# A change to a kernel

A Trainium2 kernel in Tile for eight cores. Each change is traced through the code before it is run; then its result is given, and at the end why.

## The inputs

From the reference program:

~~~python
D_MODEL = 1024
BATCH = 1
SEQ = 256
DEPTH = 2
GRID_W = 64
CTX_LEN = 256
NA_HEADS = 8
NA_HEAD_DIM = 64
NA_WIDTH = NA_HEADS * NA_HEAD_DIM
NA_KR_MAX = 8
NA_KC = 16
SC_WIDTH = D_MODEL - NA_WIDTH
SC_CONV_W = 3
IN_WIDTH = 3 * NA_WIDTH + 3 * SC_WIDTH
CONF_CONV_W = 31
N_EXPERTS = 16
N_GROUPS = 4
EXPERTS_PER_GROUP = N_EXPERTS // N_GROUPS
TOP_K = 2
EXPERT_FF = 512
N_EVEN = (DEPTH + 1) // 2
N_ODD = DEPTH // 2
EPS = 1e-6
kernel_name = "hybrid_natten_shortconv_conformer_grouped_moe_dit"
SPLITS = [NA_WIDTH, 2 * NA_WIDTH, 3 * NA_WIDTH, 3 * NA_WIDTH + SC_WIDTH, 3 * NA_WIDTH + 2 * SC_WIDTH]
_drawn_inputs = setup_float32
def setup_float32(seed: int = 0) -> dict:
    key = jax.random.key(0)
    ks = iter(jax.random.split(key, 32))
    nrm = lambda shape, s: jax.random.normal(next(ks), shape, jnp.float32) * s
    d = D_MODEL
    return {
        "x": nrm((BATCH, SEQ, d), 1.0),
        "c": nrm((BATCH, d), 1.0),
        "ctx": nrm((BATCH, CTX_LEN, d), 1.0),
        "c_ctx": nrm((d,), 1.0),
        "norm1_g": 1.0 + nrm((DEPTH, d), 0.02),
        "norm2_g": 1.0 + nrm((DEPTH, d), 0.02),
        "w_mod": nrm((DEPTH, d, 6 * d), 0.5 * d ** -0.5),
        "b_mod": nrm((DEPTH, 6 * d), 0.02),
        "na_w_in": nrm((N_EVEN, d, IN_WIDTH), d ** -0.5),
        "na_rpb": nrm((N_EVEN, NA_HEADS, 2 * NA_KR_MAX - 1, 2 * NA_KC - 1), 0.02),
        "sc_conv_w": nrm((N_EVEN, SC_CONV_W, SC_WIDTH), SC_CONV_W ** -0.5),
        "ab_w_out": nrm((N_EVEN, d, d), d ** -0.5),
        "cf_pw1_w": nrm((N_ODD, d, 2 * d), d ** -0.5),
        "cf_pw1_b": nrm((N_ODD, 2 * d), 0.02),
        "cf_dw_w": nrm((N_ODD, CONF_CONV_W, d), CONF_CONV_W ** -0.5),
        "cf_dw_b": nrm((N_ODD, d), 0.02),
        "cf_ln_g": 1.0 + nrm((N_ODD, d), 0.02),
        "cf_ln_b": nrm((N_ODD, d), 0.02),
        "cf_pw2_w": nrm((N_ODD, d, d), d ** -0.5),
        "cf_pw2_b": nrm((N_ODD, d), 0.02),
        "router_w": nrm((d, N_EXPERTS), d ** -0.5),
        "router_b": nrm((N_EXPERTS,), 0.01),
        "moe_w1": nrm((DEPTH, N_EXPERTS, d, EXPERT_FF), d ** -0.5),
        "moe_w3": nrm((DEPTH, N_EXPERTS, d, EXPERT_FF), d ** -0.5),
        "moe_w2": nrm((DEPTH, N_EXPERTS, EXPERT_FF, d), EXPERT_FF ** -0.5),
        "final_g": 1.0 + nrm((d,), 0.02),
    }
def setup_float32(seed=0):
    import zlib
    import numpy as np
    out = dict(_drawn_inputs(seed))
    spreads = {}
    factors = {'na_rpb': 64.0,
     'cf_pw1_b': 5.407,
     'cf_ln_g': 16.992,
     'cf_ln_b': 7.218,
     'cf_pw2_b': 13.894,
     'final_g': 8.093}
    for name, (base, spread) in spreads.items():
        noise = np.random.default_rng([zlib.crc32(name.encode()), seed]).standard_normal(out[name].shape)
        drawn = base * np.exp(spread * noise) if base else spread * noise
        out[name] = __import__('jax').numpy.asarray(drawn.astype(out[name].dtype))
    for name, factor in factors.items():
        out[name] = (out[name] * factor).astype(out[name].dtype)
    return out
def setup_inputs():
    return {k: jnp.asarray(v).astype(jnp.bfloat16) for k, v in setup_float32(0).items()}
~~~

## The kernel

This version passes the check below. Parts that the changes do not touch are left out, as marked.

~~~python
import numpy as np
import ml_dtypes
import concourse.bass as bass
from concourse import mybir
from concourse.expressions import smax, smin
BF = mybir.dt.bfloat16
F32 = mybir.dt.float32
I32 = mybir.dt.int32
ALU = mybir.AluOpType
AF = mybir.ActivationFunctionType
AX = mybir.AxisListType
RG = [list(range(8))]
EPS = 1e-6
D = 1024
CAP = 128
def input_shard_spec():
    a = ("core_a", "core_b", "hbm")
    return {
        "na_rpb": (None, a, None, None),
        "sc_conv_w": (None, None, a),
        "ab_w_out": (None, None, a),
        "cf_dw_w": (None, None, a),
        "cf_dw_b": (None, a),
        "cf_pw2_w": (None, None, a),
        "cf_pw2_b": (None, a),
    }
def host_consts():
    ident = np.eye(128, dtype=np.float32)
# ... lines 29 to 38 left out
    v01 = np.tile(valid, (2, 4))
    vneg = (v01 - 1.0) * 30000.0
    upper = upper + 1024.0 * ident
    iota = np.tile(np.arange(128, dtype=np.float32), (128, 1))
    bf = np.concatenate([ident, flip, upper, ones, v01, vneg, iota], axis=1)
    return bf.astype(ml_dtypes.bfloat16)
def kernel(tc, ins, outs):
    nc = tc.nc
    V, S, G, T, SP = nc.vector, nc.scalar, nc.gpsimd, nc.tensor, nc.sync
    pid = nc.partition_id()
    cbf_d = nc.inline_tensor(host_consts(), name="kconst_bf")
    with tc.sbuf_pool(name="sb", bufs=1) as p, tc.psum_pool(name="pa", bufs=4) as pa, \
            tc.psum_pool(name="pb", bufs=2) as pb, tc.psum_pool(name="pss", bufs=2) as pss:
        def bank(pool, tag, dt=F32):
            return pool.tile([128, 512 if dt == F32 else 1024], dt, name=tag + ("f" if dt == F32 else "h"), tag=tag)
        def A4(dt=F32):
            return bank(pa, "a", dt)
        def B2(dt=F32):
            return bank(pb, "b", dt)
        def SM(dt=F32):
            return bank(pss, "s", dt)
        shared = {"abR": "R1", "pay4R": "R1", "pay8R": "R1", "sq": "sq", "sq4": "sq", "sq5": "sq", "sq8": "sq",
                  "pay5R": "payR", "tg": "PT", "gcs": "rbc", "us": "sgm", "early_a": "w1_1", "early_b": "w3_1", "early_c": "w2_1"}
        def sb(shape, dt, name):
            base = name[2:] if name[:2] in ("M0", "M1", "O0", "O1") and name[2:] != "x1" else name
            return p.tile(shape, dt, name=name, tag=shared.get(base, base))
        def wait_for(dma, inst):
            tc.add_manual_dep(dma.ins, inst.ins.name, mybir.DependencyInfo(mybir.DependencyClass.Sync, mybir.DependencyReason.DATA), reason="load window")
# ... lines 67 to 81 left out
        S.dma_start(out=kb[:, 0:128], in_=cbf_d[:, 0:128])
        S.dma_start(out=ct[0:8, :], in_=ins["c"].rearrange("a (k d) -> (a k) d", d=128))
        S.dma_start(out=ct[8:16, :], in_=ins["c_ctx"].rearrange("(k d) -> k d", d=128))
        SP.dma_start(out=xin[:, 0:2, :], in_=ins["x"][0].rearrange("(i p) d -> p i d", p=128))
        SP.dma_start(out=wmA, in_=ins["w_mod"][0].rearrange("(k p) n -> p k n", p=128)[:, :, bass.ds(pid * 256, 256)])
        SP.dma_start(out=xin[:, 2:4, :], in_=ins["ctx"][0].rearrange("(i p) d -> p i d", p=128))
        pr1 = sb([128, 128], BF, "pr1")
        S.dma_start(out=pr1[0:16, :], in_=ins["norm1_g"].rearrange("l (k d) -> (l k) d", d=128))
        S.dma_start(out=pr1[16:32, :], in_=ins["norm2_g"].rearrange("l (k d) -> (l k) d", d=128))
        S.dma_start(out=pr1[32:128, :], in_=ins["b_mod"].rearrange("l (k d) -> (l k) d", d=128))
# ... lines 92 to 98 left out
        small = [(pr3[60:63, 64:128], ins["sc_conv_w"][0]), (pr3[28:44, 0:64], dw[0:31:2, 0:64]), (pr3[28:43, 64:128], dw[1:31:2, 0:64]),
                 (pr3[44:59, 0:64], dw[1:31:2, 64:128]), (pr3[44:60, 64:128], dw[0:31:2, 64:128]),
                 (pr3[0:8, :], ins["cf_ln_g"].rearrange("a (k d) -> (a k) d", d=128)), (pr3[8:16, :], ins["cf_ln_b"].rearrange("a (k d) -> (a k) d", d=128)),
                 (pr3[16:24, :], ins["final_g"].rearrange("(k d) -> k d", d=128)), (pr3[24:25, :], ins["cf_pw1_b"][0:1, bass.ds(pid * 128, 128)]),
                 (pr3[25:26, :], ins["cf_pw1_b"][0:1, bass.ds(pid * 128 + 1024, 128)]), (pr3[26:27, :], ins["cf_dw_b"][0:1, :]), (pr3[27:28, :], ins["cf_pw2_b"][0:1, :])]
        small += [(rwo[:], ins["router_w"][bass.ds(pid * 128, 128), :]), (rbr[:], ins["router_b"].rearrange("(a e) -> a e", a=1))]
        for o, i_ in small[0:6]:
            G.dma_start(out=o, in_=i_)
# ... lines 107 to 116 left out
        def load_projections(gate):
            for s in (0, 1, 2, 4, 5, 3):
                d = SP.dma_start(out=win[:, :, s, :], in_=ins["na_w_in"][0].rearrange("(k p) n -> p k n", p=128)[:, :, bass.ds(s * 512 + pid * 64, 64)])
                wait_for(d, gate)
            SP.dma_start(out=kb[:, 128:1152], in_=cbf_d[:, 128:1152])
            rp = ins["na_rpb"][0, 0, 0, 0:1]
            for t in range(2):
                for rr in range(2):
                    r = 2 * t + rr
                    ap = bass.AP(tensor=rp.tensor, offset=(7 - r) * 31 - 48, ap=[[1, 64], [31, 4], [1, 64]])
                    SP.dma_start(out=braw[rr * 64:rr * 64 + 64, t, :].rearrange("p (a b) -> p a b", a=4), in_=ap)
            wmb = ins["w_mod"][0].rearrange("(k p) n -> p k n", p=128)
            big = [(wmB[:, h * 4:h * 4 + 4], wmb[:, h * 4:h * 4 + 4, bass.ds(pid * 512 + 2048, 512)]) for h in range(2)]
            big += [(wout[0:64], ins["ab_w_out"][0][0:512].rearrange("(k p) n -> p k n", p=64)), (wout[64:128], ins["ab_w_out"][0][512:1024].rearrange("(k p) n -> p k n", p=64))]
            for o, i_ in big:
                SP.dma_start(out=o, in_=i_)
            SP.dma_start(out=rw[:], in_=ins["router_w"].rearrange("(k p) e -> p k e", p=128))
        moe_w = {}
        def weight(nm, l):
            if (nm, l) not in moe_w:
                moe_w[nm, l] = sb([128, 2, 4, 1024] if nm == "w2" else [128, 2, 8, 512], BF, f"{nm}_{l}")
            return moe_w[nm, l]
        wmC = sb([128, 8, 768], BF, "wmC")
        pw1 = sb([128, 8, 256], BF, "pw1")
        pw2 = sb([128, 8, 128], BF, "pw2")
        def ex(name, l, e):
            t = ins[name][l]
            return t[bass.ds(pid + 8 * e, 1)].rearrange("a r n -> (a r) n").rearrange("(k p) n -> p k n", p=128)
        def up_chunk(l, e, hf, j):
            sn = ("w1", "w3")[j]
            nm = "moe_" + sn
            return lambda: SP.dma_start(out=weight(sn, l)[:, e, :, hf * 256:hf * 256 + 256], in_=ex(nm, l, e)[:, :, hf * 256:hf * 256 + 256])
        def dn_chunk(l, e, n):
            return lambda: SP.dma_start(out=weight("w2", l)[:, e, :, n * 512:n * 512 + 512], in_=ex("moe_w2", l, e)[:, :, n * 512:n * 512 + 512])
        def moe_chunks(l):
            return [up_chunk(l, e, hf, j) for e in range(2) for hf in range(2) for j in range(2)] + [dn_chunk(l, e, n) for e in range(2) for n in range(2)]
        wm1 = ins["w_mod"][1].rearrange("(k p) n -> p k n", p=128)
        pwv = ins["cf_pw1_w"][0].rearrange("(k p) n -> p k n", p=128)
        c_mod1 = lambda: SP.dma_start(out=wmC[:, :, 0:256], in_=wm1[:, :, bass.ds(pid * 256, 256)])
        c_mod2 = [(lambda h: lambda: SP.dma_start(out=wmC[:, h * 4:h * 4 + 4, 256:768], in_=wm1[:, h * 4:h * 4 + 4, bass.ds(pid * 512 + 2048, 512)]))(h) for h in range(2)]
        c_pw1 = [(lambda h: lambda: SP.dma_start(out=pw1[:, :, h * 128:h * 128 + 128], in_=pwv[:, :, bass.ds(pid * 128 + h * 1024, 128)]))(h) for h in (1, 0)]
        c_pw2 = lambda: SP.dma_start(out=pw2[:], in_=ins["cf_pw2_w"][0].rearrange("(k p) n -> p k n", p=128))
        m0, m1c = moe_chunks(0), moe_chunks(1)
        plan = [m0[0:2], m0[2:4], m0[4:12] + [c_mod1] + c_pw1, c_mod2[:1], c_mod2[1:] + [c_pw2] + m1c[0:3], m1c[3:5], m1c[5:7], m1c[7:], []]
        def window(i, inst):
            for f in plan[i]:
                d = f()
                if inst is not None:
                    wait_for(d, inst)
        ident = kb[:, 0:128]
        flip = kb[:, 128:256]
        upper = kb[:, 256:384]
        onesb = kb[:, 384:512]
        v01 = kb[:, 512:768]
        vneg = kb[:, 768:1024]
        iota = iota2 = kb[:, 1024:1152]
        kf = sb([128, 128], F32, "kf")
        V.tensor_copy(kf[:], ident)
        identf = kf[:]
        id2 = sb([128, 64], BF, "id2")
        V.tensor_tensor(id2[:], ident[:, 0:64], ident[:, 64:128], op=ALU.add)
        epst = sb([128, 1], F32, "epst")
        V.memset(epst[:], EPS)
        def exchange(pairs, pattern, mode, stream=None):
            with tc.collective(replica_groups=RG, shared_outs=[d for d, _ in pairs], sems=len(pairs), stream=stream) as cc:
                incs = [cc.remote_dma_broadcast_einops(d, s_, remote_sem=sem, **{mode: pattern}) for (d, s_), sem in zip(pairs, cc.sems)]
                for (d, _), sem, inc in zip(pairs, cc.sems, incs):
                    cc.wait_inc(sem, inc, acquire=[d])
        def allgather(*pairs, stream=None):
            exchange(pairs, "R p f -> S p R f", "repeat", stream)
        def alltoall(*pairs):
            exchange(pairs, "R p S f -> S p R f", "rearrange")
        gates, hooks = {}, {}
        def follow(inst, prev):
            tc.add_manual_dep(inst.ins, prev.ins.name, mybir.DependencyInfo(mybir.DependencyClass.NoSync, mybir.DependencyReason.SCHED_ONLY), reason="issue order")
            return inst
        def table(name, after):
            follow(S.preload_act_table_set(name), after)
        LNEXP, SILU = "natural_log_exp_and_others", "silu_and_others"
        def rstd_of(ss, n, name, scale=1.0 / D):
            ln = sb([128, n], F32, name + "_ln")
            S.activation(ln[:], ss, AF.Ln, bias=epst[:], scale=scale)
            rs = sb([128, n], F32, name + "_rs")
            hooks["exp"] = S.activation(rs[:], ln[:], AF.Exp, scale=-0.5)
            return rs
        def warm(n, prev, dst, cols=512):
            for _ in range(n):
                m = T.matmul(dst[:, 0:cols], zer[:, 0:128], zer[:, 0:cols], start=True, stop=True)
                if prev is not None:
                    follow(m, prev)
            return m
        wt = A4()
        warm(7, None, wt)
        ctp = SM(BF)
        ctt = T.transpose(ctp[:, 0:16], ct[:], ident[0:16, 0:16])
        cte = sb([128, 16], F32, "cte")
        hooks["cte"] = S.activation(cte[:], ctp[:, 0:16], AF.Exp, scale=-1.0)
        V.tensor_scalar(cte[:], cte[:], 1e30, 1.0, op0=ALU.min, op1=ALU.add)
        V.reciprocal(cte[:], cte[:])
        sT = sb([128, 8, 2], BF, "sT")
        hooks["sT"] = V.tensor_tensor(sT[:].rearrange("p k v -> p v k"), ctp[:, 0:16].rearrange("p (v k) -> p v k", v=2), cte[:].rearrange("p (v k) -> p v k", v=2), op=ALU.mult)
        def modmm(w, nb, v, name, c0=0, stream=None, prev=None, prevc=None):
            ps = SM()
            for b in range(nb):
                for k in range(8):
                    mm = T.matmul(ps[:, b * v:b * v + v], w[:, k, c0 + b * 128:c0 + b * 128 + 128], sT[:, k, 0:v], start=(k == 0), stop=(k == 7))
                    if prev is not None:
                        follow(mm, prev)
            hooks["gemv"] = mm
            loc = sb([128, nb * v], F32, name + "_l")
            gates[name] = V.tensor_copy(loc[:], ps[:, 0:nb * v])
            if prevc is not None:
                follow(gates[name], prevc)
            al = sb([128, 8, nb * v], F32, name + "_a")
            allgather((al[:], loc[:]), stream=stream)
# ... lines 232 to 237 left out
        window(0, None)
        qkx, qkc = B2(), B2()
        prp = SM(BF)
        lprp = follow(T.transpose(prp[:, 0:128], pr1[:], ident), warm(3, hooks["gemv"], qkx))
        prm = sb([128, 128], F32, "prm")
        prmc = S.copy(prm[:], prp[:, 0:128])
        def g1n(l):
            return prm[:, l * 8:l * 8 + 8]
        def g2n(l):
            return prm[:, 16 + l * 8:24 + l * 8]
        def bm(l, c):
            return prm[:, 32 + l * 48 + c * 8:40 + l * 48 + c * 8]
        ssx = sb([128, 4], F32, "ssx")
        def square(i, prev):
            if i % 2 == 0:
                q = S.activation(xn[:, i, :], xin[:, i, :], AF.Square, accum_out=ssx[:, i:i + 1])
            else:
                q = V.scalar_tensor_tensor(xn[:, i, :], xin[:, i, :], 1.0, xin[:, i, :], op0=ALU.mult, op1=ALU.mult, accum_out=ssx[:, i:i + 1])
            return follow(q, prev)
        def normx(i, prev):
            return follow(V.tensor_scalar(xn[:, i, :], xin[:, i, :], rsx[i // 2][:, i % 2:i % 2 + 1], None, op0=ALU.mult), prev)
# ... lines 259 to 276 left out
        def pe(inst):
            nonlocal ordered
            if ordered is not None:
                follow(inst, ordered)
            ordered = inst
            return inst
# ... lines 283 to 321 left out
        follow(V.tensor_tensor(bmask, braw, v01.unsqueeze(1).to_broadcast([128, 2, 256]), op=ALU.mult), kx)
        V.tensor_tensor(bmask, bmask, vneg.unsqueeze(1).to_broadcast([128, 2, 256]), op=ALU.add)
# ... lines 324 to 355 left out
        PT = sb([128, 4, 256], BF, "PT")
        def normalise(t):
            V.reciprocal(rsums[t][:], rsums[t][:])
            V.tensor_scalar(prob[:, t], prob[:, t], rsums[t][:], None, op0=ALU.mult)
            pt = A4(BF)
            for kt in range(4):
                last = T.transpose(pt[:, kt * 128:kt * 128 + 128], prob[:, t, kt * 128:kt * 128 + 128], ident)
            return pt, last
# ... lines 364 to 387 left out
        def biased(m, l, c, name):
            t = sb([128, 8], F32, name)
            V.tensor_tensor(t[:], m, bm(l, c), op=ALU.add)
            return t
        def own(t, name, prev=None):
            o = sb([128, 1], F32, name)
            c = V.tensor_copy(o[:], t[:, bass.ds(pid, 1)])
            if prev is not None:
                follow(c, prev)
            return o
        def scaled(m, l, c, g, name):
            t = biased(m, l, c, name)
            V.scalar_tensor_tensor(t[:], t[:], 1.0, g, op0=ALU.add, op1=ALU.mult)
            return t
# ... lines 402 to 410 left out
        def layer_consts(l, m, prev=None):
            n = f"L{l}"
            d = dict()
            def seq(inst):
                if d.get("last") is not None:
                    follow(inst, d["last"])
                d["last"] = inst
            d["last"] = prev
            def bias(c, nm):
                t = sb([128, 8], F32, nm)
                seq(V.tensor_tensor(t[:], m[:, (c - 2) * 8:(c - 2) * 8 + 8], bm(l, c), op=ALU.add))
                return t
            def pick(t, nm):
                o = sb([128, 1], F32, nm)
                seq(V.tensor_copy(o[:], t[:, bass.ds(pid, 1)]))
                return o
# ... lines 427 to 433 left out
            seq(V.tensor_scalar(d["arw"][:], rwf[:], d["A2o"][:], None, op0=ALU.mult))
            d["g2o"] = pick(g2, n + "g2o")
            shh = sb([128, 8], BF, n + "shh")
            seq(V.tensor_copy(shh[:], d["sh2"][:]))
            def token_bias(prev_pe, prev_v):
                cp = SM()
                for k in range(8):
                    mm = T.matmul(cp[:, 0:16], shh[:, k:k + 1].to_broadcast([128, 128]), rw[:, k, :], start=(k == 0), stop=(k == 7))
                    if prev_pe is not None:
                        follow(mm, prev_pe)
                ctok = sb([128, 16], F32, n + "ctok")
                c = V.tensor_copy(ctok[:], cp[:, 0:16])
                if prev_v is not None:
                    follow(c, prev_v)
                d["ctok"], d["gate"] = ctok, c
            d["token_bias"] = token_bias
            return d
        dj = sb([128, 32, 64], BF, "dj")
        def diagonals(a, b, prev):
            for j in range(a, b):
                follow(V.tensor_scalar(dj[:, j, :], id2[:], pm3[:, 28 + j:29 + j], None, op0=ALU.mult), prev)
        def out_stage(l, yps, res, d, win_i):
            n = f"O{l}"
            x1 = sb([128, 256], F32, n + "x1")
            xa = sb([128, 256], BF, n + "xa")
            sq = sb([128, 256], BF, n + "sq")
            for t in range(2):
                c = slice(t * 128, t * 128 + 128)
                V.scalar_tensor_tensor(x1[:, c], yps[t], d["g1o"][:], res[:, c], op0=ALU.mult, op1=ALU.add)
                S.activation(sq[:, c], x1[:, c], AF.Square)
                V.tensor_scalar(xa[:, c], x1[:, c], d["A2o"][:], None, op0=ALU.mult)
# ... lines 465 to 471 left out
            for i in range(2):
                ltr = T.transpose(tp[:, i * 128:i * 128 + 128], xa[:, i * 128:i * 128 + 128], ident)
            d["token_bias"](ltr, stc)
            d["ltr"] = ltr
            pay = sb([128, 256], BF, n + "pay")
            rdy = S.copy(pay[:], tp[:, 0:256])
            stR = sb([128, 8, 34], F32, n + "stR")
            payR = sb([128, 8, 256], BF, n + "payR")
            allgather((stR[:], st[:]), (payR[:], pay[:]))
            window(win_i, d["gate"])
            return x1, payR, stR
        def moe(l, payR, stR, d, res, win_i, mid=None):
            n = f"M{l}"
            first = A4()
            warm(16 if l == 0 else 24, d["ltr"], first)
            red = sb([128, 2, 17], F32, n + "red")
            V.reduce_sum(red[:].rearrange("p a b -> p (a b)"), stR[:].rearrange("p r f -> p f r"), axis=AX.X)
            rs = rstd_of(red[:, :, 16], 2, n + "rs")
            lg = sb([128, 2, 16], F32, n + "lg")
            for i in range(2):
                V.scalar_tensor_tensor(lg[:, i], red[:, i, 0:16], rs[:, i:i + 1], d["ctok"][:], op0=ALU.mult, op1=ALU.add)
            sc = sb([128, 2, 16], F32, n + "sc")
            table(SILU, S.activation(sc[:], lg[:], AF.Exp, scale=-1.0))
            V.tensor_scalar(sc[:], sc[:], 1e30, 1.0, op0=ALU.min, op1=ALU.add)
            V.reciprocal(sc[:], sc[:])
            sel = sb([128, 2, 16], F32, n + "sel")
            V.tensor_tensor(sel[:], sc[:], rb[:].unsqueeze(1).to_broadcast([128, 2, 16]), op=ALU.add)
            P = sb([128, 2, 4, 4, 4], F32, n + "P")
            for i in range(2):
                V.tensor_tensor(P[:, i], sc[:, i].rearrange("p (g e) -> p g e", g=4).unsqueeze(2).to_broadcast([128, 4, 4, 4]), rbx[:], op=ALU.add)
            V.tensor_tensor(P[:].rearrange("p i g a b -> p (i g a) b"), P[:].rearrange("p i g a b -> p (i g a) b"),
                            sel[:].rearrange("p i e -> p (i e)").unsqueeze(2).to_broadcast([128, 32, 4]), op=ALU.add)
            rm = sb([128, 2, 16], F32, n + "rm")
            V.reduce_max(rm[:].rearrange("p i e -> p (i e)"), P[:].rearrange("p i g a b -> p (i g a) b"), axis=AX.X)
            gm = sb([128, 2], F32, n + "gm")
            V.reduce_max(gm[:], rm[:], axis=AX.X)
            mask = sb([128, 2, 16], F32, n + "mask")
            V.tensor_tensor(mask[:], rm[:], gm[:].unsqueeze(2).to_broadcast([128, 2, 16]), op=ALU.is_ge)
            mko = sb([128, 2, 2], BF, n + "mko")
            V.tensor_copy(mko[:].unsqueeze(3), mask[:].rearrange("p i (h r) -> p i h r", h=2)[:, :, :, bass.ds(pid, 1)])
            mkb = sb([128, 2, 16], BF, n + "mkb")
            V.tensor_copy(mkb[:], mask[:])
            pp = SM()
            T.matmul(pp[:, 0:2], upper, mko[:, 0, :], start=True, stop=True)
            T.matmul(pp[:, 2:4], upper, mko[:, 1, :], start=True, stop=False)
            T.matmul(pp[:, 2:4], onesb, mko[:, 0, :], start=False, stop=True)
            T.matmul(pp[:, 4:6], onesb, mko[:, 0, :], start=True, stop=False)
            lpp = T.matmul(pp[:, 4:6], onesb, mko[:, 1, :], start=False, stop=True)
            cp = SM()
            for i in range(2):
                lcp = follow(T.matmul(cp[:, 0:16], onesb, mkb[:, i], start=(i == 0), stop=(i == 1)), lpp)
            warm(3, lcp, first)
            ci = sb([1, 2], I32, n + "ci")
            pos = sb([128, 2, 2], F32, n + "pos")
            V.tensor_scalar(pos[:].rearrange("p i e -> p (i e)"), pp[:, 0:4], -1024.0, None, op0=ALU.add)
            sg = sb([128, 2, 2, 128], BF, n + "sg")
            for e in range(2):
                for i in range(2):
                    lsg = V.tensor_scalar(sg[:, i, e], iota, pos[:, i, e:e + 1], rs[:, i:i + 1], op0=ALU.is_equal, op1=ALU.mult)
            V.tensor_scalar(ci[:], pp[0:1, 4:6], 16.0, 128.0, op0=ALU.max, op1=ALU.min)
            top = sb([1, 1], I32, n + "top")
            follow(V.reduce_max(top[:], cp[0:1, 0:16], axis=AX.X), lsg)
            hg = sb([128, 2, 8, 128], BF, n + "hg")
            shape = [T.shape_register(2 * l + e) for e in range(2)]
            act = sb([128, 2, 4, 128], BF, n + "act")
            yc = sb([128, 2, 1024], BF, n + "yc")
            def gather(e):
                for kk in range(2):
                    ps = first if e + kk == 0 else A4()
                    for k4 in range(4):
                        for i in range(2):
                            lastg = T.matmul(ps[:, k4 * 128:k4 * 128 + 128], payR[:, kk * 4 + k4, i * 128:i * 128 + 128], sg[:, i, e], start=(i == 0), stop=(i == 1))
                    if kk == 0:
                        hooks["hg"] = V.tensor_tensor(hg[:, e, 0:4], ps[:].rearrange("p (a b) -> p a b", a=4), d["sh2"][:, 0:4].unsqueeze(2).to_broadcast([128, 4, 128]), op=ALU.add)
                    else:
                        for k4 in range(4):
                            k = 4 + k4
                            S.activation(hg[:, e, k], ps[:, k4 * 128:k4 * 128 + 128], AF.Identity, bias=d["sh2"][:, k:k + 1])
                return lastg
            def up(e, hf):
                ps = A4()
                for f in range(2):
                    for (w, o) in ((weight("w1", l), 0), (weight("w3", l), 256)):
                        for k in range(8):
                            fo = (hf * 2 + f) * 128
                            o_, m_ = ps[:, o + f * 128:o + f * 128 + 128], hg[:, e, k]
                            if k > 0:
                                o_, m_ = o_.shape_from_register(shape[e]), m_.shape_from_register(shape[e])
                            mm = T.matmul(o_, w[:, e, k, fo:fo + 128], m_, start=(k == 0), stop=(k == 7))
                            follow(mm, ms)
                si = sb([128, 256], F32, n + f"si{hf}")
                last = S.activation(si[:], ps[:, 0:256], AF.Silu)
                prod = V.tensor_tensor(act[:, e, hf * 2:hf * 2 + 2].rearrange("p a b -> p (a b)"), si[:], ps[:, 256:512], op=ALU.mult)
                hooks["prod"] = prod
                return last
            lastg = gather(0)
            if l == 0:
                diagonals(0, 12, hooks["hg"])
            cnt = [T.value_load(ci[0:1, e:e + 1], min_val=16, max_val=128) for e in range(2)]
            ms = T.move_shape(shape, [[(1, c)] for c in cnt])
            follow(ms, lastg)
            up(0, 0)
            gather(1)
            hg1 = hooks["hg"]
            up(0, 1)
            up(1, 0)
            last = up(1, 1)
            table(LNEXP, last)
            if l == 0:
                diagonals(12, 20, hooks["prod"])
            ws = sb([128, 2, 16], F32, n + "ws")
            V.tensor_tensor(ws[:], mask[:], sc[:], op=ALU.mult)
            wsum = sb([128, 2], F32, n + "wsum")
            V.reduce_sum(wsum[:], ws[:], axis=AX.X)
            V.reciprocal(wsum[:], wsum[:])
            gt = sb([128, 2, 2], F32, n + "gt")
            V.tensor_tensor(gt[:].unsqueeze(3), ws[:].rearrange("p i (h r) -> p i h r", h=2)[:, :, :, bass.ds(pid, 1)],
                            wsum[:].unsqueeze(2).unsqueeze(3).to_broadcast([128, 2, 2, 1]), op=ALU.mult)
            gs = sb([128, 2, 2, 128], BF, n + "gs")
            gtp = B2(BF)
            for i in range(2):
                for e in range(2):
                    g_ = V.tensor_scalar(gs[:, i, e], iota, pos[:, i, e:e + 1], gt[:, i, e:e + 1], op0=ALU.is_equal, op1=ALU.mult)
                    follow(g_, hg1)
                    T.transpose(gtp[:, e * 256 + i * 128:e * 256 + i * 128 + 128], gs[:, i, e], ident)
            gT = sb([128, 2, 256], BF, n + "gT")
            V.tensor_copy(gT[:].rearrange("p e t -> p (e t)"), gtp[:, 0:512])
            for e in range(2):
                for nn in range(2):
                    ps = A4()
                    for f in range(4):
                        lastd = T.matmul(ps[:], act[:, e, f], weight("w2", l)[:, e, f, nn * 512:nn * 512 + 512], start=(f == 0), stop=(f == 3))
                    if e == 1 and nn == 1:
                        S.copy(yc[:, e, 512:800], ps[:, 0:288])
                        V.tensor_copy(yc[:, e, 800:1024], ps[:, 288:512])
                    elif nn == 0:
                        S.copy(yc[:, e, 0:512], ps[:])
                    else:
                        ycv = V.tensor_copy(yc[:, e, 512:1024], ps[:])
                        if l == 0:
                            diagonals(20, 32, ycv)
                if e == 1 and mid is not None:
                    mid(lastd)
            def second_pass(sums):
                V.tensor_scalar(pos[:], pos[:], -float(CAP), None, op0=ALU.add)
                tp2 = A4(BF)
                for i in range(2):
                    for e in range(2):
                        V.tensor_scalar(sg[:, i, e], iota2, pos[:, i, e:e + 1], rs[:, i:i + 1], op0=ALU.is_equal, op1=ALU.mult)
                        V.tensor_scalar(gs[:, i, e], iota2, pos[:, i, e:e + 1], gt[:, i, e:e + 1], op0=ALU.is_equal, op1=ALU.mult)
                        T.transpose(tp2[:, e * 256 + i * 128:e * 256 + i * 128 + 128], gs[:, i, e], ident)
                V.tensor_copy(gT[:].rearrange("p e t -> p (e t)"), tp2[:, 0:512])
                for kk in range(4):
                    pg = A4()
                    for k2 in range(2):
                        for i in range(2):
                            T.matmul(pg[:, k2 * 256:k2 * 256 + 256], payR[:, kk * 2 + k2, i * 128:i * 128 + 128], sg[:, i].rearrange("p e s -> p (e s)"), start=(i == 0), stop=(i == 1))
                    for k2 in range(2):
                        k = kk * 2 + k2
                        V.tensor_scalar(hg[:, :, k], pg[:, k2 * 256:k2 * 256 + 256].rearrange("p (e s) -> p e s", e=2), d["sh2"][:, k:k + 1], None, op0=ALU.add)
                for e in range(2):
                    p1, p3 = A4(), A4()
                    for k in range(8):
                        T.matmul(p1[:], hg[:, e, k], weight("w1", l)[:, e, k], start=(k == 0), stop=(k == 7))
                    for k in range(8):
                        T.matmul(p3[:], hg[:, e, k], weight("w3", l)[:, e, k], start=(k == 0), stop=(k == 7))
                    for hf in range(2):
                        c = slice(hf * 256, hf * 256 + 256)
                        si = sb([128, 256], F32, n + f"si{hf}")
                        lsi = S.activation(si[:], p1[:, c], AF.Silu)
                        V.tensor_tensor(yc[:, e, c], si[:], p3[:, c], op=ALU.mult)
                    pt = A4(BF)
                    for f in range(4):
                        T.transpose(pt[:, f * 128:f * 128 + 128], yc[:, e, f * 128:f * 128 + 128], ident)
                    V.tensor_copy(act[:, e].rearrange("p f s -> p (f s)"), pt[:, 0:512])
                    for nn in range(2):
                        pd = A4()
                        for f in range(4):
                            T.matmul(pd[:], act[:, e, f], weight("w2", l)[:, e, f, nn * 512:nn * 512 + 512], start=(f == 0), stop=(f == 3))
                        V.tensor_copy(yc[:, e, nn * 512:nn * 512 + 512], pd[:])
                table(LNEXP, lsi)
                for kk in range(4):
                    pd = A4()
                    for k2 in range(2):
                        k = kk * 2 + k2
                        for e in range(2):
                            T.matmul(pd[:, k2 * 256:k2 * 256 + 256], yc[:, e, k * 128:k * 128 + 128], gT[:, e], start=(e == 0), stop=(e == 1))
                    for t in range(2):
                        V.tensor_copy(a2i[t][:, kk * 2:kk * 2 + 2], pd[:].rearrange("p (k t c) -> p k t c", k=2, t=2)[:, :, t])
                alltoall((hg[:, 0], a2i[0][:]), (hg[:, 1], a2i[1][:]))
                for r in range(8):
                    T.matmul(sums, ident, hg[:, :, r], start=(r == 0), stop=(r == 7))
                V.scalar_tensor_tensor(res[:], sums, d["g2o"][:], res[:], op0=ALU.mult, op1=ALU.add)
            a2i = [sb([128, 8, 128], BF, n + f"a2i{t}") for t in range(2)]
            a2o = [sb([128, 8, 128], BF, n + f"a2o{t}") for t in range(2)]
            for t in range(2):
                for kk in range(2):
                    ps = A4()
                    for k4 in range(4):
                        k = kk * 4 + k4
                        for e in range(2):
                            lsc = T.matmul(ps[:, k4 * 128:k4 * 128 + 128], yc[:, e, k * 128:k * 128 + 128], gT[:, e, t * 128:t * 128 + 128], start=(e == 0), stop=(e == 1))
                    o = a2i[t][:, kk * 4:kk * 4 + 4].rearrange("p a b -> p (a b)")
                    S.copy(o[:, 0:288], ps[:, 0:288])
                    rdy = V.tensor_copy(o[:, 288:512], ps[:, 288:512])
            alltoall((a2o[0][:], a2i[0][:]), (a2o[1][:], a2i[1][:]))
            window(win_i, rdy)
            sums = [B2(), B2()]
            warm(3, lsc, sums[0])
            most = nc.values_load(top[0:1, 0:1], min_val=0, max_val=256)
            with tc.If(most > CAP, preferred_fallthrough_block=False):
                second_pass(sums[0][:, 128:384])
            for t in range(2):
                for r in range(8):
                    T.matmul(sums[t][:, 0:128], ident, a2o[t][:, r, :], start=(r == 0), stop=(r == 7))
            return [sums[t][:, 0:128] for t in range(2)]
        def chan_sum(dst, src):
            for i in range(2):
                m = T.matmul(dst[:, i:i + 1], src[:, i * 128:i * 128 + 128], onesb[:, 0:1], start=True, stop=True)
            return m
        lay0 = layer_consts(0, modB[:].rearrange("p r b -> p (r b)"), p2)
        yps = [B2(), B2()]
        for t in range(2):
            for k in range(8):
                T.matmul(yps[t][:, 0:128], wout[:, k, :], abR[:, t, k, :], start=(k == 0), stop=(k == 7))
        x1, payR, stR = out_stage(0, [y[:, 0:128] for y in yps], xres[:], lay0, 2)
        c1 = {}
        def early_mod(prev):
            m = modmm(wmC, 2, 1, "modC1", stream="mod", prev=prev)
            m = m[:].rearrange("p r b -> p (r b)")
            c1["sh1b"] = biased(m[:, 0:8], 1, 0, "sh1b")
            c1["A1b"] = scaled(m[:, 8:16], 1, 1, g1n(1), "A1b")
            c1["A1bo"] = own(c1["A1b"], "A1bo")
        m0s = moe(0, payR, stR, lay0, x1, 3, early_mod)
        sh1b, A1bo = c1["sh1b"], c1["A1bo"]
        fgo = own(fg, "fgo", hooks["prod"])
# ... lines 708 to 715 left out
        for t in range(2):
            c = slice(t * 128, t * 128 + 128)
            V.scalar_tensor_tensor(x2[:, c], m0s[t], lay0["g2o"][:], x1[:, c], op0=ALU.mult, op1=ALU.add)
            V.tensor_scalar(pay4[:, t], x2[:, c], A1bo[:], None, op0=ALU.mult)
            S.activation(sq[:, c], x2[:, c], AF.Square)
# ... lines 721 to 733 left out
        ss4 = sb([128, 2], F32, "ss4")
        V.reduce_sum(ss4[:], st4R[:].rearrange("p r f -> p f r"), axis=AX.X)
        rs4 = rstd_of(ss4[:], 2, "rs4")
        pag = [B2() for _ in range(2)]
        def bcast(v, dst):
            for i in range(2):
                m = T.matmul(dst[:, i * 128:i * 128 + 128], v[:, i:i + 1].to_broadcast([128, 128]), identf, start=True, stop=True)
            return m
        def pw1mm(h):
            for k in range(8):
                last = T.matmul(pag[h][:, 0:256].rearrange("p (t c) -> p t c", t=2), pw1[:, k, h * 128:h * 128 + 128], pay4R[:, :, k], start=(k == 0), stop=(k == 7))
            return last
# ... lines 746 to 757 left out
        V.scalar_tensor_tensor(uw[0:64, 0, 15:271], tg[0:64, 0], cab[0:64, 0:1], sgm[0:64], op0=ALU.add, op1=ALU.mult)
        table(LNEXP, S.copy(uw[64:128, 0, 14:270], uw[0:64, 0, 15:271]))
        V.scalar_tensor_tensor(uw[64:128, 1, 15:271], tg[64:128, 0], cab[64:128, 0:1], sgm[64:128], op0=ALU.add, op1=ALU.mult)
        lastu = V.tensor_copy(uw[0:64, 1, 14:270], uw[64:128, 1, 15:271])
        modC2 = modmm(wmC, 4, 1, "modC2", c0=256, stream="mod", prev=lastp, prevc=lastu)
        cv = B2()
        warm(3, lastp, cv)
        for j in range(16):
# ... lines 766 to 772 left out
        chan_sum(lp5[:, 0:2], vb)
        yps1 = [B2(), B2()]
        warm(5, chan_sum(lp5[:, 2:4], sq5), yps1[0])
        st5 = sb([128, 4], F32, "st5")
# ... lines 777 to 826 left out
            V.scalar_tensor_tensor(x4[:, t], m1s[i], lay1["g2o"][:], x3[:, t], op0=ALU.mult, op1=ALU.add)
# ... lines 828 to 846 left out
~~~

## The check

Each version is built for the chip and then run in the instruction-level simulator with its race detector on. The run must end, and the outputs must be finite and agree with the reference within bounds. A version can fail by a data race, a semaphore race, a deadlock, NaN or inf, wrong values, a read of memory that it has not written, or a refusal by the build. The simulator fills memory that was never written with NaN and refuses most reads of bytes that still belong to an earlier tile. Tile gives a tile its slot at its first write; tiles of one tag take their slots in the order in which the code first writes them, while other ready work may be reordered; a deadlock over slots is found when the kernel is built.

## Change 1, to the kernel above

~~~diff
--- before.py
+++ after.py
@@ -157,7 +157,7 @@
         c_pw1 = [(lambda h: lambda: SP.dma_start(out=pw1[:, :, h * 128:h * 128 + 128], in_=pwv[:, :, bass.ds(pid * 128 + h * 1024, 128)]))(h) for h in (1, 0)]
         c_pw2 = lambda: SP.dma_start(out=pw2[:], in_=ins["cf_pw2_w"][0].rearrange("(k p) n -> p k n", p=128))
         m0, m1c = moe_chunks(0), moe_chunks(1)
-        plan = [m0[0:2], m0[2:4], m0[4:12] + [c_mod1] + c_pw1, c_mod2[:1], c_mod2[1:] + [c_pw2] + m1c[0:3], m1c[3:5], m1c[5:7], m1c[7:], []]
+        plan = [m0[0:2], m0[2:4], m0[4:12] + [c_mod1] + c_pw1, c_mod2[:1], c_mod2[1:] + [c_pw2] + m1c[0:3], m1c[3:5], m1c[5:6], m1c[6:], []]
         def window(i, inst):
             for f in plan[i]:
                 d = f()
@@ -522,19 +522,87 @@
                 lcp = follow(T.matmul(cp[:, 0:16], onesb, mkb[:, i], start=(i == 0), stop=(i == 1)), lpp)
             warm(3, lcp, first)
             ci = sb([1, 2], I32, n + "ci")
+            top = sb([1, 1], I32, n + "top")
             pos = sb([128, 2, 2], F32, n + "pos")
             V.tensor_scalar(pos[:].rearrange("p i e -> p (i e)"), pp[:, 0:4], -1024.0, None, op0=ALU.add)
             sg = sb([128, 2, 2, 128], BF, n + "sg")
+            lci = V.tensor_scalar(ci[:], pp[0:1, 4:6], 16.0, 128.0, op0=ALU.max, op1=ALU.min)
+            ltop = follow(V.reduce_max(top[:], cp[0:1, 0:16], axis=AX.X), lci)
             for e in range(2):
                 for i in range(2):
-                    lsg = V.tensor_scalar(sg[:, i, e], iota, pos[:, i, e:e + 1], rs[:, i:i + 1], op0=ALU.is_equal, op1=ALU.mult)
-            V.tensor_scalar(ci[:], pp[0:1, 4:6], 16.0, 128.0, op0=ALU.max, op1=ALU.min)
-            top = sb([1, 1], I32, n + "top")
-            follow(V.reduce_max(top[:], cp[0:1, 0:16], axis=AX.X), lsg)
+                    lsg = follow(V.tensor_scalar(sg[:, i, e], iota, pos[:, i, e:e + 1], rs[:, i:i + 1], op0=ALU.is_equal, op1=ALU.mult), ltop)
+            ws = sb([128, 2, 16], F32, n + "ws")
+            follow(V.tensor_tensor(ws[:], mask[:], sc[:], op=ALU.mult), lsg)
+            wsum = sb([128, 2], F32, n + "wsum")
+            V.reduce_sum(wsum[:], ws[:], axis=AX.X)
+            V.reciprocal(wsum[:], wsum[:])
+            gt = sb([128, 2, 2], F32, n + "gt")
+            V.tensor_tensor(gt[:].unsqueeze(3), ws[:].rearrange("p i (h r) -> p i h r", h=2)[:, :, :, bass.ds(pid, 1)],
+                            wsum[:].unsqueeze(2).unsqueeze(3).to_broadcast([128, 2, 2, 1]), op=ALU.mult)
             hg = sb([128, 2, 8, 128], BF, n + "hg")
-            shape = [T.shape_register(2 * l + e) for e in range(2)]
             act = sb([128, 2, 4, 128], BF, n + "act")
             yc = sb([128, 2, 1024], BF, n + "yc")
+            gs = sb([128, 2, 2, 128], BF, n + "gs")
+            gT = sb([128, 2, 256], BF, n + "gT")
+            a2i = [sb([128, 8, 128], BF, n + f"a2i{t}") for t in range(2)]
+            a2o = [sb([128, 8, 128], BF, n + f"a2o{t}") for t in range(2)]
+            def second_pass():
+                sg2 = a2o[0][:, 0:4].rearrange("p (i e) s -> p i e s", i=2)
+                gs2 = a2o[0][:, 4:8].rearrange("p (i e) s -> p i e s", i=2)
+                pos2 = sb([128, 2, 2], F32, n + "pos2")
+                V.tensor_scalar(pos2[:], pos[:], -float(CAP), None, op0=ALU.add)
+                tp2 = A4(BF)
+                for i in range(2):
+                    for e in range(2):
+                        V.tensor_scalar(sg2[:, i, e], iota2, pos2[:, i, e:e + 1], rs[:, i:i + 1], op0=ALU.is_equal, op1=ALU.mult)
+                        V.tensor_scalar(gs2[:, i, e], iota2, pos2[:, i, e:e + 1], gt[:, i, e:e + 1], op0=ALU.is_equal, op1=ALU.mult)
+                        T.transpose(tp2[:, e * 256 + i * 128:e * 256 + i * 128 + 128], gs2[:, i, e], ident)
+                V.tensor_copy(gT[:].rearrange("p e t -> p (e t)"), tp2[:, 0:512])
+                for kk in range(4):
+                    pg = A4()
+                    for k2 in range(2):
+                        for i in range(2):
+                            T.matmul(pg[:, k2 * 256:k2 * 256 + 256], payR[:, kk * 2 + k2, i * 128:i * 128 + 128], sg2[:, i].rearrange("p e s -> p (e s)"), start=(i == 0), stop=(i == 1))
+                    for k2 in range(2):
+                        k = kk * 2 + k2
+                        V.tensor_scalar(hg[:, :, k], pg[:, k2 * 256:k2 * 256 + 256].rearrange("p (e s) -> p e s", e=2), d["sh2"][:, k:k + 1], None, op0=ALU.add)
+                for e in range(2):
+                    p1, p3 = A4(), A4()
+                    for k in range(8):
+                        T.matmul(p1[:], hg[:, e, k], weight("w1", l)[:, e, k], start=(k == 0), stop=(k == 7))
+                    for k in range(8):
+                        T.matmul(p3[:], hg[:, e, k], weight("w3", l)[:, e, k], start=(k == 0), stop=(k == 7))
+                    for hf in range(2):
+                        c = slice(hf * 256, hf * 256 + 256)
+                        si = sb([128, 256], F32, n + f"si{hf}")
+                        S.activation(si[:], p1[:, c], AF.Silu)
+                        V.tensor_tensor(yc[:, e, c], si[:], p3[:, c], op=ALU.mult)
+                    pt = A4(BF)
+                    for f in range(4):
+                        T.transpose(pt[:, f * 128:f * 128 + 128], yc[:, e, f * 128:f * 128 + 128], ident)
+                    V.tensor_copy(act[:, e].rearrange("p f s -> p (f s)"), pt[:, 0:512])
+                    for nn in range(2):
+                        pd = A4()
+                        for f in range(4):
+                            T.matmul(pd[:], act[:, e, f], weight("w2", l)[:, e, f, nn * 512:nn * 512 + 512], start=(f == 0), stop=(f == 3))
+                        V.tensor_copy(yc[:, e, nn * 512:nn * 512 + 512], pd[:])
+                for kk in range(4):
+                    pd = A4()
+                    for k2 in range(2):
+                        k = kk * 2 + k2
+                        for e in range(2):
+                            T.matmul(pd[:, k2 * 256:k2 * 256 + 256], yc[:, e, k * 128:k * 128 + 128], gT[:, e], start=(e == 0), stop=(e == 1))
+                    for t in range(2):
+                        V.tensor_copy(a2i[t][:, kk * 2:kk * 2 + 2], pd[:].rearrange("p (k t c) -> p k t c", k=2, t=2)[:, :, t])
+                alltoall((hg[:, 0], a2i[0][:]), (hg[:, 1], a2i[1][:]))
+                part = A4()
+                for r in range(8):
+                    T.matmul(part[:, 0:256], ident, hg[:, :, r], start=(r == 0), stop=(r == 7))
+                V.scalar_tensor_tensor(res[:], part[:, 0:256], d["g2o"][:], res[:], op0=ALU.mult, op1=ALU.add)
+            most = nc.values_load(top[0:1, 0:1], min_val=0, max_val=256)
+            with tc.If(most > CAP, preferred_fallthrough_block=False):
+                second_pass()
+            shape = [T.shape_register(2 * l + e) for e in range(2)]
             def gather(e):
                 for kk in range(2):
                     ps = first if e + kk == 0 else A4()
@@ -579,22 +647,12 @@
             table(LNEXP, last)
             if l == 0:
                 diagonals(12, 20, hooks["prod"])
-            ws = sb([128, 2, 16], F32, n + "ws")
-            V.tensor_tensor(ws[:], mask[:], sc[:], op=ALU.mult)
-            wsum = sb([128, 2], F32, n + "wsum")
-            V.reduce_sum(wsum[:], ws[:], axis=AX.X)
-            V.reciprocal(wsum[:], wsum[:])
-            gt = sb([128, 2, 2], F32, n + "gt")
-            V.tensor_tensor(gt[:].unsqueeze(3), ws[:].rearrange("p i (h r) -> p i h r", h=2)[:, :, :, bass.ds(pid, 1)],
-                            wsum[:].unsqueeze(2).unsqueeze(3).to_broadcast([128, 2, 2, 1]), op=ALU.mult)
-            gs = sb([128, 2, 2, 128], BF, n + "gs")
             gtp = B2(BF)
             for i in range(2):
                 for e in range(2):
                     g_ = V.tensor_scalar(gs[:, i, e], iota, pos[:, i, e:e + 1], gt[:, i, e:e + 1], op0=ALU.is_equal, op1=ALU.mult)
                     follow(g_, hg1)
                     T.transpose(gtp[:, e * 256 + i * 128:e * 256 + i * 128 + 128], gs[:, i, e], ident)
-            gT = sb([128, 2, 256], BF, n + "gT")
             V.tensor_copy(gT[:].rearrange("p e t -> p (e t)"), gtp[:, 0:512])
             for e in range(2):
                 for nn in range(2):
@@ -612,58 +670,6 @@
                             diagonals(20, 32, ycv)
                 if e == 1 and mid is not None:
                     mid(lastd)
-            def second_pass(sums):
-                V.tensor_scalar(pos[:], pos[:], -float(CAP), None, op0=ALU.add)
-                tp2 = A4(BF)
-                for i in range(2):
-                    for e in range(2):
-                        V.tensor_scalar(sg[:, i, e], iota2, pos[:, i, e:e + 1], rs[:, i:i + 1], op0=ALU.is_equal, op1=ALU.mult)
-                        V.tensor_scalar(gs[:, i, e], iota2, pos[:, i, e:e + 1], gt[:, i, e:e + 1], op0=ALU.is_equal, op1=ALU.mult)
-                        T.transpose(tp2[:, e * 256 + i * 128:e * 256 + i * 128 + 128], gs[:, i, e], ident)
-                V.tensor_copy(gT[:].rearrange("p e t -> p (e t)"), tp2[:, 0:512])
-                for kk in range(4):
-                    pg = A4()
-                    for k2 in range(2):
-                        for i in range(2):
-                            T.matmul(pg[:, k2 * 256:k2 * 256 + 256], payR[:, kk * 2 + k2, i * 128:i * 128 + 128], sg[:, i].rearrange("p e s -> p (e s)"), start=(i == 0), stop=(i == 1))
-                    for k2 in range(2):
-                        k = kk * 2 + k2
-                        V.tensor_scalar(hg[:, :, k], pg[:, k2 * 256:k2 * 256 + 256].rearrange("p (e s) -> p e s", e=2), d["sh2"][:, k:k + 1], None, op0=ALU.add)
-                for e in range(2):
-                    p1, p3 = A4(), A4()
-                    for k in range(8):
-                        T.matmul(p1[:], hg[:, e, k], weight("w1", l)[:, e, k], start=(k == 0), stop=(k == 7))
-                    for k in range(8):
-                        T.matmul(p3[:], hg[:, e, k], weight("w3", l)[:, e, k], start=(k == 0), stop=(k == 7))
-                    for hf in range(2):
-                        c = slice(hf * 256, hf * 256 + 256)
-                        si = sb([128, 256], F32, n + f"si{hf}")
-                        lsi = S.activation(si[:], p1[:, c], AF.Silu)
-                        V.tensor_tensor(yc[:, e, c], si[:], p3[:, c], op=ALU.mult)
-                    pt = A4(BF)
-                    for f in range(4):
-                        T.transpose(pt[:, f * 128:f * 128 + 128], yc[:, e, f * 128:f * 128 + 128], ident)
-                    V.tensor_copy(act[:, e].rearrange("p f s -> p (f s)"), pt[:, 0:512])
-                    for nn in range(2):
-                        pd = A4()
-                        for f in range(4):
-                            T.matmul(pd[:], act[:, e, f], weight("w2", l)[:, e, f, nn * 512:nn * 512 + 512], start=(f == 0), stop=(f == 3))
-                        V.tensor_copy(yc[:, e, nn * 512:nn * 512 + 512], pd[:])
-                table(LNEXP, lsi)
-                for kk in range(4):
-                    pd = A4()
-                    for k2 in range(2):
-                        k = kk * 2 + k2
-                        for e in range(2):
-                            T.matmul(pd[:, k2 * 256:k2 * 256 + 256], yc[:, e, k * 128:k * 128 + 128], gT[:, e], start=(e == 0), stop=(e == 1))
-                    for t in range(2):
-                        V.tensor_copy(a2i[t][:, kk * 2:kk * 2 + 2], pd[:].rearrange("p (k t c) -> p k t c", k=2, t=2)[:, :, t])
-                alltoall((hg[:, 0], a2i[0][:]), (hg[:, 1], a2i[1][:]))
-                for r in range(8):
-                    T.matmul(sums, ident, hg[:, :, r], start=(r == 0), stop=(r == 7))
-                V.scalar_tensor_tensor(res[:], sums, d["g2o"][:], res[:], op0=ALU.mult, op1=ALU.add)
-            a2i = [sb([128, 8, 128], BF, n + f"a2i{t}") for t in range(2)]
-            a2o = [sb([128, 8, 128], BF, n + f"a2o{t}") for t in range(2)]
             for t in range(2):
                 for kk in range(2):
                     ps = A4()
@@ -678,9 +684,6 @@
             window(win_i, rdy)
             sums = [B2(), B2()]
             warm(3, lsc, sums[0])
-            most = nc.values_load(top[0:1, 0:1], min_val=0, max_val=256)
-            with tc.If(most > CAP, preferred_fallthrough_block=False):
-                second_pass(sums[0][:, 128:384])
             for t in range(2):
                 for r in range(8):
                     T.matmul(sums[t][:, 0:128], ident, a2o[t][:, r, :], start=(r == 0), stop=(r == 7))
~~~

### Trace

1. Hunks in order.
 - `plan`: `m1c[6]` moves from entry 6 to entry 7.
 - Count hunk: `top`, `ci` and its max are issued ahead of the four `sg` writes. `ws`, `wsum` and `gt` move up behind `lsg`. `gs`, `gT`, `a2i` and `a2o` are declared earlier.
 - `second_pass` now stands before `gather`. It has its own `pos2`, puts `sg2`/`gs2` into `a2o[0]`, and sums into `part = A4()`. It no longer calls `table(LNEXP, lsi)`.
 - `values_load` and `tc.If` move ahead of `shape`.
 - The old `ws`..`gt` block, the old `second_pass` and the old If are removed.

2. Window shift. `moe_chunks` gives indices 0..7 for the up chunks and 8..11 for the down chunks. Index 6 is e=1, hf=1, j=0, which is `w1[:, 1, :, 256:512]`. Entry 7 becomes `m1c[6:]`, so all twelve chunks are still issued once: 3 in entry 4, 2 in entry 5, 1 in entry 6 and 6 in entry 7. Is entry 7 issued before `moe(1)` reads it? The call is left out. The passing code already needed `m1c[7:]` (w3 of e=1 and hf=1, and all of w2) ahead of `up(1, 1)` and the down matmuls. Inside `moe`, `window(win_i, rdy)` comes after those reads, so entry 7 must be called before `moe(1)` begins. The same point precedes the new If.

3. Layer 0 weights. `m0[0:2]`, `m0[2:4]` and `m0[4:12]` go out in windows 0, 1 and 2. Window 2 is in `out_stage(0, ..., 2)`, before `moe(0)`. The earlier reads in `second_pass` therefore follow all twelve writes in code order.

4. Count hunk. `lci` reads `pp[0:1, 4:6]` and `ltop` reads `cp[0:1, 0:16]`. Both are PSUM reads by VectorE with one PSUM input, and they write int32 SBUF tiles of one partition. The edges run lci → ltop → each `sg` write, and from the last `sg` write → `ws`. Does the chain close a cycle? `pos` feeds `sg` and depends only on `pp`; neither `ci` nor `top` depends on `sg` any more. There is no cycle.

5. `gt`. `ws` reads `mask` and `sc`. Both are complete by then: `sc` was last written by the reciprocal and `mask` by `is_ge`. Nothing between the new and the old place rewrote either, so `gt` has the same numbers.

6. Branch agreement. The branch holds an `alltoall`, so cores that differed would hang. `top` is the maximum over `cp`, which counts `mkb` for all 16 experts over all 256 tokens. `mkb` comes from gathered `stR` and shared constants, not from a `pid` slice (`mko` uses `pid`). All eight cores compute the same `most`.

7. PSUM slots in the branch. `pa` has four slots of tag "a". `first = A4()` was written by `warm` and is next written and read in `gather(0)`, after the If, so it holds one slot through the branch. Can the branch run on three? `tp2` uses one and is freed by the copy to `gT`. Each `pg` uses one. For e=0, `p1` and `p3` use two and `pt` takes a third; the `pd` tiles follow as `p1` and `p3` are freed after hf=1. For e=1 the pattern repeats, and the four last `pd` and `part` need one each. The peak need not exceed three. Slots come from a free pool, so `first` blocks only its own slot. A strict rotation would return to it at the fourth new tile (`tp2`, `pg`, `pg`, `pg`) and wait for ever, but allocation from a free pool does not do that.

8. Other pools. `pp` and `cp` occupy the two `pss` slots; their reads are all ahead of the If. The branch takes none from `pss` or `pb`. The old use of `sums[0][:, 128:384]` is gone; `part[:, 0:256]` fp32 is 1 KiB of a 2 KiB bank. The `part` group is one start..stop chain of eight matmuls in its own bank, so the Trainium skill's PSUM page warning that a second opening matmul clears another group's bits does not bite here. In `pg` and `pd`, groups in one bank are finished one after another.

9. Scratch in `a2o[0]`. The tile is [128, 8, 128] bf16. `[:, 0:4]` as (i e) gives `sg2[128, 2, 2, 128]`, and `[:, 4:8]` gives `gs2`; they are disjoint. `sg2[:, i]` flattens to 256 contiguous columns. Each of the four (i, e) slots is written before its transpose or gather matmul. Can a peer's first-pass `alltoall` land in `a2o[0]` while this core still reads `gs2` or `sg2`? That collective names `a2o[0][:]` in `shared_outs` and comes later in the code, so readiness for it depends on the tile's earlier accessors.

10. Buffers written in both passes. In the branch `hg`, `act`, `yc`, `gT` and `a2i` are written first and consumed there. Afterwards `gather` rewrites all of `hg[:, e]` (k 0..3 by VectorE, k 4..7 by ScalarE). `up` rewrites `act`, the down copies rewrite `yc` (512 + 288 + 224 columns for e=1), `gT` is rewritten from `gtp`, and `a2i` in 288 + 224 pieces. No value leaks forward. If the branch is skipped, each of them still gets its full write before its read.

11. `pos`, `sg`, `rs`. The old branch changed `pos` in place, which would now spoil `gs` in the first pass. `pos2` receives the subtraction instead, and `sg` is untouched for `gather`. That question closes on `V.tensor_scalar(pos2[:], pos[:], ...)`.

12. `res`. The branch adds `part * g2o` into `res`. For layer 0 this is `x1`, read later by `V.scalar_tensor_tensor(x2[:, c], m0s[t], lay0["g2o"][:], x1[:, c], ...)`. The sum contains both parts in either order. `d["g2o"]` is made in `layer_consts`, before `moe`.

13. Collective in the branch. `hg` is its destination after its p1/p3 reads, `wait_inc` acquires it, and `part` reads it next. The source `a2i` is rewritten only by the first pass, an access that Tile tracks. The DMA page of the Trainium skill orders DMAs by completion semaphore only; Tile generates those waits.

14. Activation tables. `table(SILU, ...)` follows the last Exp. Silu inside the branch and Silu/Identity after it fit that order, and `table(LNEXP, last)` comes after `up(1, 1)`. Dropping the branch's LNEXP load is consistent.

15. First use in a conditional block. `payR`, the weights, `hg`, `act`, `yc`, `gT`, `a2i` and `a2o[0]` now meet their first access on some engines inside a branch that may be skipped. Would a wait made only in the branch be missed by `gather`? A schedule that credited a skipped wait would race on `payR`. The If is scheduled as a discrete unit and Tile owns all semaphores; no printed line shows a skipped wait being credited. This stays the residual risk, together with slots granted inside the branch.

16. Registers and space. `value_load(ci)` and `move_shape` remain after `gather(0)`, and `shape` is created after the If and before `up`. `pos2` is the only new tag, 16 bytes per partition before padding; growth is small.

17. Weighing. No certain fault was found. The riskiest new access is the scratch in `a2o[0]`, closed by the later collective naming `a2o[0][:]` as shared output. Next come the three free "a" slots, which suffice, and then first accesses under the If. A pass is expected; a hang over slots or an unsynchronised read past a skipped branch would be the alternative.

Verdict before the run: it passes the check (chance of passing: 69 in 100).

### Result

The version deadlocked.

~~~text
concourse.bass_interp.DeadlockException: Deadlock detected!
Tile ah_697 (needed by I-694, BassTileConditionalBlock from kernel.py::603) is waiting for a slot of tag 'a' of pool 'pa' (bufs=4); only 1 of that tag's slots is held (by af_594), but this control-flow block can't start until as many are free as its body uses.
If the tiles on a line above must be live at the same time, raise bufs= for their tag or give some of them another tag.
Core 0, ins I-875, InstTensorTensor from kernel.py::613 deadlocked waiting for instruction I-724, InstTensorScalarPtr from kernel.py::568 to complete in instruction I-875
Core 0, ins I-875, InstTensorTensor from kernel.py::613 deadlocked waiting for instruction I-741, InstMatmult from kernel.py::572 to complete in instruction I-875
Core 0, ins I-875, InstTensorTensor from kernel.py::613 deadlocked waiting for instruction I-861, InstMatmult from kernel.py::600 to complete in instruction I-875
Core 0, ins I-875, InstTensorTensor from kernel.py::613 deadlocked waiting for instruction I-749, InstMatmult from kernel.py::574 to complete in instruction I-875
Core 0, ins I-875, InstTensorTensor from kernel.py::613 deadlocked waiting for instruction I-858, InstMatmult from kernel.py::600 to complete in instruction I-875
Core 0, ins I-875, InstTensorTensor from kernel.py::613 deadlocked waiting for instruction I-743, InstMatmult from kernel.py::572 to complete in instruction I-875
Core 0, ins I-875, InstTensorTensor from kernel.py::613 deadlocked waiting for instruction I-751, InstMatmult from kernel.py::574 to complete in instruction I-875
Core 0, ins I-875, InstTensorTensor from kernel.py::613 deadlocked waiting for instruction I-855, InstRemoteWaitInc from kernel.py::184 to complete in instruction I-875
Core 0, ins I-875, InstTensorTensor from kernel.py::613 deadlocked waiting for instruction I-723, InstTensorScalarPtr from kernel.py::568 to complete in instruction I-875
Core 0, ins I-875, InstTensorTensor from kernel.py::613 deadl
~~~

## Trying a fix

The message names I-694, the conditional block of line 603, which asks for ah_697. That is likely `tp2 = A4(BF)`, the body's first "h" tile. One of the four slots of tag 'a' is held by af_594, likely `first`, and the block starts only when as many slots are free as its body uses. So three do not suffice. `first` is written by `warm(...)` before the If, but `ps = first if e + kk == 0 else A4()` still uses it in `gather(0)`. The change moved the If ahead of that use: the block waits for `first`, whose release waits for code behind the block. A repair can end the life of `first` before the If. Giving `gather` its own tile does so and keeps the early branch. The InstTensorTensor lines are cut off; they name instructions waiting behind this.

~~~diff
--- before.py
+++ after.py
@@ -606,5 +606,5 @@
             def gather(e):
                 for kk in range(2):
-                    ps = first if e + kk == 0 else A4()
+                    ps = A4()
                     for k4 in range(4):
                         for i in range(2):
~~~

The last use of `first` is then `warm(3, lcp, first)`, ahead of the If, so all four slots can become free. Written and never read is already the pattern of `wt`. `gather(0)` takes a slot after the branch and starts its groups with `start=True`, so it needs nothing from the warm matmuls. What remains is a fault that the deadlock hid: SBUF tiles first written inside the block, or a left-out holder of a slot in layer 1. Chance of passing: 77 in 100.

The patched version passed the check.

The pass confirms that ending the life of `first` before the If frees the block, and the early branch stays. The patch cures the fault. It gives up only that `gather(0)` reuses the bank of the warm matmuls. The slips that the forecast feared did not show; the patched version was not run on a chip. Against "they name instructions waiting behind this": each of those lines has one waiter, I-875, and names what it waits for.

## Why change 1 failed

The deciding rule comes from the message: a control-flow block cannot start until as many slots of the tag are free as its body uses. `second_pass` asks for 20 tiles of tag "a" in turn, and three free slots were too few.

In the passing kernel the If stood after `gather`, the up and the down matmuls, so `first` had already been consumed. The build stops while the instructions are being ordered, so no program exists and nothing reaches a chip.

The trace in hindsight. Step 7 went wrong. It saw that `first` "holds one slot through the branch", then closed with "The peak need not exceed three" and "allocation from a free pool does not do that". It assumed, without checking, that the block could start as long as its peak fitted the three free slots.

Two printed facts pointed the other way: an If is scheduled as one discrete unit, and `gather(0)` overwrites `hg` that the branch reads and writes, so `first`, while `gather(0)` used it, could not be freed before the branch. The exact reservation rule stands only in the message. Step 17 repeats the error in "the three free "a" slots, which suffice". The possible missed wait past a skipped branch that step 15 left open did not show: the patched version keeps those first accesses in the branch and passes.

To carry over. When an If moves ahead of the last use of a live pool tile, compare the slots of that tag its body can use with those still free at its start, and check whether the holder's release waits on the block.
